# A change to a kernel

A Trainium2 kernel in raw Bass. Each change is traced through the code before it is run; then its result is given, and at the end why.

## The inputs

From the reference program:

~~~python
D_MODEL = 1024
BATCH = 1
SEQ = 256
DEPTH = 2
N_A_LAYERS = DEPTH // 2
N_B_LAYERS = DEPTH - N_A_LAYERS
RET_HEADS = 4
RET_QK_DIM = D_MODEL // RET_HEADS
RET_V_DIM = 2 * RET_QK_DIM
RET_CHUNK = 128
RET_THETA = 10000.0
RET_IN_WIDTH = 2 * RET_HEADS * RET_QK_DIM + 2 * RET_HEADS * RET_V_DIM
DIFF_HEADS = 8
DIFF_HEAD_DIM = D_MODEL // (2 * DIFF_HEADS)
DIFF_V_DIM = 2 * DIFF_HEAD_DIM
ROPE_THETA = 500000.0
ROPE_DIM = DIFF_HEAD_DIM // 4
Q_BLOCK = 128
PEER_HEADS = 8
PEER_N_KEYS = 128
PEER_N_EXPERTS = PEER_N_KEYS * PEER_N_KEYS
PEER_KEY_DIM = 256
PEER_TOPK = 16
PEER_CHUNK = 128
DN_ALPHA = (2 * DEPTH) ** 0.25
DN_BETA = (8 * DEPTH) ** -0.25
LN_EPS = 1e-5
DEPTH_2 = 1
CHUNK = 64
D_A = D_MODEL // 2
N_A = 64
H_A = D_A // N_A
LORA_W = max(32, int(round(1.8 * D_A ** 0.5 / 32)) * 32)
LORA_A = max(32, int(round(1.8 * D_A ** 0.5 / 32)) * 32)
LORA_G = max(32, int(round(0.6 * D_A ** 0.8 / 32)) * 32)
LNX_EPS = 64e-5
D_B = D_MODEL // 2
HD_B = 64
def setup_inputs(seed=0):
    out = dict(first_inputs(seed))
    for name, value in second_inputs(seed + 1).items():
        if name != "x":
            out[name + "_2"] = value
    return out
def setup_inputs(seed=0):
    import zlib
    import numpy as np
    out = dict(_drawn_inputs(seed))
    spreads = {}
    factors = {'diff_subln_g': 6.605,
     'rwkv_w_up_2': 8.0,
     'rwkv_a0_2': 5.395,
     'rwkv_k_k_2': 4.751,
     'rwkv_k_a_2': 3.59,
     'rwkv_lnx_g_2': 4.011,
     'rwkv_lnx_b_2': 8.0,
     'fox_q_norm_2': 7.01,
     'fox_k_norm_2': 7.829,
     'ffn2_norm_2': 3.04}
    for name, (base, spread) in spreads.items():
        noise = np.random.default_rng([zlib.crc32(name.encode()), seed]).standard_normal(out[name].shape)
        drawn = base * np.exp(spread * noise) if base else spread * noise
        out[name] = __import__('jax').numpy.asarray(drawn.astype(out[name].dtype))
    for name, factor in factors.items():
        out[name] = (out[name] * factor).astype(out[name].dtype)
    return out
~~~

## The kernel

This version passes the check below. Parts that the changes do not touch are left out, as marked.

~~~python
import math
from contextlib import ExitStack
import numpy as np
import concourse.bass as bass
from concourse import mybir
F32 = mybir.dt.float32
U32 = mybir.dt.uint32
FR = mybir.dt.float32r
ALU = mybir.AluOpType
ACT = mybir.ActivationFunctionType
AX = mybir.AxisListType.X
T = 256
DM = 1024
UNIT = 1024
NR = 4
NH = 3
ALPHA = 4.0 ** 0.25
LN_EPS = 1e-5
LNX_EPS = 64e-5
RMS_EPS = 1e-6
NEG = -1e30
ACT_ONEHOTS = 3
LAM_INIT = 0.8 - 0.6 * math.exp(-0.3)
COLS = {}
# ... lines 25 to 29 left out
NCOL = _n
CON = {}
_n = 0
for _name, _w in (("ident", 128), ("iota", 128), ("causal", 256), ("dcos", 16), ("dsin", 16), ("mhalf", 8),
                  ("bdones", 128), ("eye2", 64)):
    CON[_name] = _n
    _n += _w
NCON = _n
RT = 512 + 512 + 4 * 384
MK = 64 * 9
class Queue:
    def __init__(self, sem, chain):
        self.sem, self.chain = sem, chain
        self.n = 0
        self.ops = []
        self.free = False
    def put(self, fn, waits, sig=True):
        waits = list(waits)
        if self.chain and self.n and not self.free:
            waits.append((self.sem, self.n))
        if sig:
            self.n += 1
        self.ops.append((waits, fn, self.sem if sig else None))
        return (self.sem, self.n)
    def emit(self, eng):
        seen = {}
        for waits, fn, sem in self.ops:
            for s, v in waits:
                if seen.get(s.name, 0) < v:
                    seen[s.name] = v
                    eng.wait_ge(s, v)
            ins = fn(eng)
            if sem is not None:
                ins.then_inc(sem, 1)
class Elem(Queue):
    def tt(self, out, a, b, op, *w):
        return self.put(lambda e: e.tensor_tensor(out, a, b, op), w)
    def ts(self, out, a, s1, s2, op0, op1, *w):
        if s2 is None:
            return self.put(lambda e: e.tensor_scalar(out, a, s1, None, op0), w)
        return self.put(lambda e: e.tensor_scalar(out, a, s1, s2, op0, op1), w)
    def stt(self, out, a, s, b, op0, op1, *w):
        return self.put(lambda e: e.scalar_tensor_tensor(out=out, in0=a, scalar=s, in1=b, op0=op0, op1=op1), w)
    def copy(self, out, a, *w):
        return self.put(lambda e: e.tensor_copy(out, a), w)
    def set(self, out, v, *w):
        return self.put(lambda e: e.memset(out, v), w)
    def red(self, out, a, op, *w):
        return self.put(lambda e: e.tensor_reduce(out, a, AX, op), w)
    def recip(self, out, a, *w):
        return self.put(lambda e: e.reciprocal(out, a), w)
    def bn(self, out, a, *w):
        return self.put(lambda e: e.bn_stats(out, a), w)
    def bna(self, out, a, *w):
        return self.put(lambda e: e.bn_aggr(out, a), w)
    def max8(self, out, a, *w):
        return self.put(lambda e: e.max(out, a), w)
    def idx8(self, out, m, a, *w):
        return self.put(lambda e: e.max_index(out, m, a), w)
    def rep8(self, out, m, a, *w):
        return self.put(lambda e: e.match_replace(out, m, a, -3e38), w)
    def scan(self, out, a, b, *w):
        return self.put(lambda e: e.tensor_tensor_scan(out, a, b, 0.0, ALU.mult, ALU.add), w)
class Scalar(Queue):
    def act(self, out, a, f, *w, bias=0.0, scale=1.0, acc=None):
        if acc is None:
            return self.put(lambda e: e.activation(out, a, f, bias=bias, scale=scale), w)
        return self.put(lambda e: e.activation(out, a, f, bias=bias, scale=scale, accum_out=acc), w)
    def copy(self, out, a, *w):
        return self.put(lambda e: e.activation(out, a, ACT.Copy), w)
class Tensor(Queue):
    def mark(self):
        return (self.sem, self.n)
    def mm(self, out, l, r, start, stop, *w, sig=False):
        return self.put(lambda e: e.matmul(out, l, r, start=start, stop=stop), w, sig)
    def tr(self, out, a, ident, *w, sig=False):
        return self.put(lambda e: e.transpose(out, a, ident), w, sig)
class Bank:
    def __init__(self, t):
        self.ap = t[:, :]
        self.free = ()
def b3(ap, shape, at):
    return ap.unsqueeze(at).broadcast_to(shape)
def program(nc, A, out, stop=99):
    ctx = ExitStack()
    with ctx:
        def sb(name, n):
            return ctx.enter_context(nc.sbuf_tensor(name, [128, n], F32))
        def sem(name):
            return ctx.enter_context(nc.semaphore(name))
        def both(name, n):
            at = -(-nc.sbuf_base // 32) * 32
            t = sb(name, n)
            return t, nc.alloc_sbuf_tensor_at(name + "_r", [128, n], FR, offset=at)
        def sbr(name, n):
            return ctx.enter_context(nc.sbuf_tensor(name, [128, n], FR))
        W, WF = both("W", 32768)
# ... lines 127 to 134 left out
        small = sb("small", 128)
        selT = sb("selT", 768)
        nselt = sb("nsel", 256)
        nsel = nselt[:, :]
        oht, ohr = both("oht", 2048)
        xT = xTr[:, :].rearrange("p (c t) -> p c t", c=8)
        x = xt[:, :].rearrange("p (a d) -> p a d", a=2)
        banks = [Bank(ctx.enter_context(nc.psum_tensor(f"ps{i}", [128, 512], F32))) for i in range(8)]
        PE = Tensor(sem("s_pe"), False)
        DV = Elem(sem("s_dve"), True)
        PL = Elem(sem("s_pool"), True)
        AC = Scalar(sem("s_act"), True)
        def C(name, w=None):
            o = CON[name]
            return con[:, o:o + (w or {"ident": 128, "iota": 128, "causal": 256, "dcos": 16, "dsin": 16,
                                       "mhalf": 8, "bdones": 128, "eye2": 64}[name])]
        ident = C("ident")
        def pc(name, i=0, rows=slice(0, 128)):
            return col[rows, COLS[name] + i:COLS[name] + i + 1]
        top = [0]
        def alloc(n, at=None):
            if at is not None:
                top[0] = at
            o = top[0]
            top[0] += n
            assert top[0] <= 32768, top[0]
            return W[:, o:o + n]
        def parts(chunks):
            o = top[0]
            alloc(chunks * 512)
            return WF[:, o:o + chunks * 512].rearrange("p (c t) -> p c t", c=chunks)
        nb = [0]
        pool = [list(range(8))]
        def bank():
            b = banks[pool[0][nb[0] % len(pool[0])]]
            nb[0] += 1
            return b
        def weave(parts):
            parts = [[g, list(p), 0] for g, p in parts]
            whole, at = pool[0], nb[0]
            while parts:
                for q in list(parts):
                    pool[0], nb[0] = q[1], q[2]
                    if next(q[0], "end") == "end":
                        parts.remove(q)
                    q[2] = nb[0]
            pool[0], nb[0] = whole, at
# ... lines 182 to 184 left out
        def load(pairs, *w):
            s = load_sems[nl[0]]
            nl[0] += 1
            for i, (o, a) in enumerate(pairs):
                def go(e, o=o, a=a):
                    e.dma_start(o, a).then_inc(s, 16)
                PL.ops.append((list(w) if i == 0 else [], go, None))
            return (s, 16 * len(pairs))
# ... lines 193 to 199 left out
        def as32(ap):
            return ap.bitcast(F32)
        def arrive(i):
            return (sem_ring[i % NR], 16 * (i // NR + 1))
        def split(i):
            if i in done or i >= len(plan) or plan[i][1]:
                return
            n = sum(not raw for _, raw in plan[:i]) % NH
            r, h, l = ring[i % NR][:, :], hi[n][:, :], lo[n][:, :]
            t = AC.copy(h, r, arrive(i), *([used[n]] if n in used else []))
            q = sub[0]
            t = q.tt(l, r, as32(h), ALU.subtract, t)
            released[i] = t
            done[i] = (n, t)
# ... lines 214 to 227 left out
        def to_T(src, nchunk, dst, waits):
            toks = []
            for c in range(0, nchunk, 2):
                b = bank()
                k = 0
                for j in range(2):
                    for tt in range(2):
                        t = PE.tr(b.ap[:, j * 256 + tt * 128:j * 256 + tt * 128 + 128], src(tt, c + j), ident,
                                  *(list(waits) + list(b.free) if k == 0 else []), sig=k == 3)
                        k += 1
# ... lines 238 to 242 left out
        def to_parts(src, nchunk, dst, waits, gain=None):
            for c in range(0, nchunk, 2):
                b = bank()
                k = 0
                for j in range(2):
                    for tt in range(2):
                        t = PE.tr(b.ap[:, j * 256 + tt * 128:j * 256 + tt * 128 + 128], src(tt, c + j), ident,
                                  *(list(waits) + list(b.free) if k == 0 else []), sig=k == 3)
                        k += 1
                pv = b.ap.rearrange("p (j t) -> p j t", j=2)
                if gain is None:
                    e = AC.copy(dst[:, c:c + 2, 0:256], pv, t)
                    e = DV.tt(dst[:, c:c + 2, 256:512], pv, as32(dst[:, c:c + 2, 0:256]), ALU.subtract, e)
                else:
                    for j in range(2):
                        e = AC.act(dst[:, c + j, 0:256], pv[:, j, :], ACT.Identity, t, scale=pc(gain, c + j))
                    for j in range(2):
                        e = DV.stt(dst[:, c + j, 256:512], pv[:, j, :], pc(gain, c + j),
                                   as32(dst[:, c + j, 0:256]), ALU.mult, ALU.subtract, e)
                b.free = (e,)
            return [e]
        def mat_t(src, waits):
            n, (h, l), arr = take(src)
            b = bank()
            for k in range(8):
                PE.mm(b.ap, h[:, k * 128:k * 128 + 128], xT[:, k, :], k == 0, False,
                      *((arr, *waits, *b.free) if k == 0 else ()))
                tok = PE.mm(b.ap[:, 0:256], l[:, k * 128:k * 128 + 128], xT[:, k, 0:256], False, k == 7, sig=k == 7)
            used[n] = tok
            return b, tok
        HS = [oht[:, 0:256], oht[:, 256:512]]
# ... lines 274 to 276 left out
        def halves(out, b, tok, *w):
            u = hn[0] % 2
            hn[0] += 1
            t = AC.copy(hs[u], b.ap[:, 256:512], tok, *hs_used[u])
            t = DV.tt(out, b.ap[:, 0:256], hs[u], ALU.add, t, *w)
            hs_used[u] = (t,)
            b.free = (t,)
            return t
        def mat_n(srcs, waits):
            bs = [bank(), bank()]
            for q, src in enumerate(srcs):
                n, (h, l), arr = take(src)
# ... lines 289 to 301 left out
        def mat_out(srcs, lhs, waits, prep=None):
            bs = [bank() for _ in range(4)]
            n_ = len(srcs)
            pt = prep(0) if prep else None
# ... lines 306 to 330 left out
        def rsqrt(outp, inp, n, scale, eps, *w):
            t = DV.ts(outp, inp, scale, eps, ALU.mult, ALU.add, *w)
            mh = C("mhalf", 1)
            shp = list(outp.shape)
            return PL.tt(outp, outp, mh.broadcast_to(shp) if len(shp) == 2 else b3(mh, shp, 1), ALU.pow, t)
        def layer_norm(bs, tok, gbtok):
# ... lines 337 to 345 left out
            for tt in range(2):
                DV.ts(x[:, tt, :], x[:, tt, :], rs_mv[:, tt, 0:1], rs_r[:, tt:tt + 1], ALU.subtract, ALU.mult, t)
                DV.tt(x[:, tt, :], x[:, tt, :], gbt[:, 0:1024], ALU.mult, gbtok)
                t = DV.tt(x[:, tt, :], x[:, tt, :], gbt[:, 1024:2048], ALU.add)
            return t
        def rms(xs, xtok):
            for tt in range(2):
                t = AC.act(xs[:, tt, :], x[:, tt, :], ACT.Square, xtok, acc=rs_s[:, tt:tt + 1])
            t = rsqrt(rs_r, rs_s, 2, 1.0 / DM, RMS_EPS, t)
            for tt in range(2):
                t = DV.ts(xs[:, tt, :], x[:, tt, :], rs_r[:, tt:tt + 1], None, ALU.mult, None, t)
            return t
        def gb_load(i, *w):
            return load([(gbt[:, 0:1024], prow(2 * i, 1024)), (gbt[:, 1024:2048], prow(2 * i + 1, 1024))], *w)
        def prow(r, n):
            return A["prow"][r:r + 1, 0:n].broadcast_to([128, n])
        def flow():
            ld0 = load([(con[:, :], A["con"]), (x, A["x"].rearrange("(a p) d -> p a d", p=128)), (col[:, :], A["pcol"])])
            tabs = alloc(RT, 0)
            ldr = load([(tabs, A["rtab"])])
            xtok = to_parts(lambda tt, c: x[:, tt, c * 128:c * 128 + 128], 8, xT, [ld0])
            def retention(xtok):
                CS, SC = tabs[:, 0:512], tabs[:, 512:1024]
                masks = tabs[:, 1024:].rearrange("p (h n) -> p h n", h=4)
                qk = [alloc(512) for _ in range(2)]
                m1, m2 = alloc(512), alloc(512)
                sT = alloc(384)
                v = [alloc(512) for _ in range(2)]
                sg = [alloc(512) for _ in range(2)]
                yn = [alloc(512) for _ in range(2)]
                st, mv, rr = alloc(12), alloc(4), alloc(2)
                xq = [alloc(512) for _ in range(2)]
                ygT = parts(16)
                ptok = None
                for h in range(4):
                    for z in range(2):
                        for j in range(2):
                            b, t = mat_t(A["ret_qk"][(h * 2 + z) * 2 + j], xtok)
                            halves(xq[z][:, j * 256:j * 256 + 256], b, t)
                        DV.tt(m1, xq[z], CS, ALU.mult, ldr)
                        DV.tt(m2, xq[z], SC, ALU.mult)
                        DV.tt(qk[z][:, 0:256], m1[:, 0:256], m1[:, 256:512], ALU.subtract)
                        qt = DV.tt(qk[z][:, 256:512], m2[:, 0:256], m2[:, 256:512], ALU.add)
                    bs, t = mat_n([A["ret_vg"][h * 8 + j] for j in range(4)], xtok)
                    for tt in range(2):
                        vt = AC.copy(v[tt], bs[tt].ap, t)
                        bs[tt].free = (vt,)
                    b = bank()
                    q, k = qk
                    for c in range(2):
                        PE.mm(b.ap[:, 0:256], k[:, c * 256:c * 256 + 128], q[:, c * 256:c * 256 + 256], c == 0, c == 1,
                              *((qt, *b.free) if c == 0 else ()))
                    for c in range(2):
                        t = PE.mm(b.ap[:, 256:384], k[:, c * 256 + 128:c * 256 + 256], q[:, c * 256 + 128:c * 256 + 256],
                                  c == 0, c == 1, sig=c == 1)
                    st_t = DV.tt(sT, b.ap[:, 0:384], masks[:, h, :], ALU.mult, t)
                    b.free = (st_t,)
                    bs, t = mat_n([A["ret_vg"][h * 8 + 4 + j] for j in range(4)], xtok)
                    for tt in range(2):
                        gt = AC.act(sg[tt], bs[tt].ap, ACT.Silu, t, *([ptok] if ptok else []))
                        bs[tt].free = (gt,)
                    ys = [bank(), bank()]
                    PE.mm(ys[0].ap, sT[:, 0:128], v[0], True, True, st_t, vt, *ys[0].free)
                    PE.mm(ys[1].ap, sT[:, 128:256], v[0], True, False, *ys[1].free)
                    t = PE.mm(ys[1].ap, sT[:, 256:384], v[1], False, True, sig=True)
                    for tt in range(2):
                        DV.bn(st[:, tt * 6:tt * 6 + 6], ys[tt].ap, t)
                        DV.bna(mv[:, tt * 2:tt * 2 + 2], st[:, tt * 6:tt * 6 + 6])
                    mvv = mv.rearrange("p (a s) -> p a s", a=2)
                    r = rsqrt(rr, mvv[:, :, 1], 2, 1.0, LN_EPS)
                    for tt in range(2):
                        d = DV.ts(yn[tt], ys[tt].ap, mv[:, tt * 2:tt * 2 + 1], rr[:, tt:tt + 1], ALU.subtract, ALU.mult, r)
                        ys[tt].free = (d,)
                        ptok = DV.tt(yn[tt], yn[tt], sg[tt], ALU.mult, gt)
                    if h == 3:
                        gbtok = gb_load(0, gt)
                    yt = to_parts(lambda tt, c: yn[tt][:, c * 128:c * 128 + 128], 4, ygT[:, h * 4:h * 4 + 4, :], [ptok])
                bs, t = mat_out([A["ret_out"][i] for i in range(16)], lambda k: ygT[:, k, :], yt)
                return layer_norm(bs, t, gbtok)
            xn = retention(xtok)
            def peer_flow(l, xn, gbi):
                xtok = to_parts(lambda tt, c: x[:, tt, c * 128:c * 128 + 128], 8, xT, [xn])
                Wv = W[:, :].rearrange("p (a t) -> p a t", t=256)
                A0 = 64
                qT = alloc(4096, A0 * 256).rearrange("p (c t) -> p c t", c=16)
                sc = [alloc(2048) for _ in range(2)]
                scw = alloc(2048)
                cand = alloc(2048)
                cw = alloc(256)
                s16 = alloc(256)
                i16f = alloc(256)
                topv, ev = alloc(128), alloc(128)
                jf = [alloc(128) for _ in range(2)]
                ssum, rinv = alloc(8), alloc(8)
                picks = [[alloc(128) for _ in range(3)] for _ in range(2)]
                i16u, posu, ju = alloc(256).bitcast(U32), alloc(128).bitcast(U32), alloc(128).bitcast(U32)
                for i in range(16):
                    b, t = mat_t(A["peer_q"][l * 16 + i], xtok)
                    qt = halves(qT[:, i, :], b, t)
                kt = [take(A["peer_k"][l * 2 + j], True) for j in range(2)]
                for tt in range(2):
                    for g in range(4):
                        b = bank()
                        for j in range(4):
                            hp = g * 4 + j
                            at = (hp % 8) * 128
                            t = PE.mm(b.ap[:, j * 128:j * 128 + 128], qT[:, hp, tt * 128:tt * 128 + 128],
                                      kt[hp // 8][1][:, at:at + 128], True, True,
                                      *((qt, kt[hp // 8][2], *b.free) if j == 0 else ()), sig=j == 3)
                        e = AC.copy(sc[tt][:, g * 512:g * 512 + 512], b.ap, t)
                        b.free = (e,)
                for i, _, _ in kt:
                    released[i] = t
                sctok = e
                ut = [oht[:, 512:768], oht[:, 768:1024]]
                utt = [(), ()]
                late = []
                def u_unit(i):
                    b, t = mat_t(A["peer_u"][l * 128 + i], xtok)
                    t = halves(ut[i % 2], b, t, *utt[i % 2])
                    e = gelu()
                    late.append((i, t))
                    return e
                def gelu():
                    e = None
                    if late:
                        i, t = late.pop()
                        e = AC.act(Wv[:, i, :], ut[i % 2], ACT.Gelu_apprx_tanh, t)
                        utt[i % 2] = (e,)
                    return e
                res = {}
                def topk():
                    for tt in range(2):
                        s = sc[tt].rearrange("p (c n) -> p c n", c=16)
                        sw = scw.rearrange("p (c n) -> p c n", c=16)
                        for c in range(16):
                            o = c * 16
                            DV.max8(s16[:, o:o + 8], s[:, c, :], sctok)
                            DV.idx8(i16u[:, o:o + 8], s16[:, o:o + 8], s[:, c, :])
                            DV.rep8(sw[:, c, :], s16[:, o:o + 8], s[:, c, :])
                            yield
                            DV.max8(s16[:, o + 8:o + 16], sw[:, c, :])
                            DV.idx8(i16u[:, o + 8:o + 16], s16[:, o + 8:o + 16], sw[:, c, :])
                            yield
                        DV.copy(i16f, i16u)
                        yield
                        sv = s16.rearrange("p (h z n) -> p h z n", h=8, z=2)
                        iv = i16f.rearrange("p (h z n) -> p h z n", h=8, z=2)
                        c4 = cand.rearrange("p (h i j) -> p h i j", h=8, i=16)
                        for h in range(8):
                            DV.tt(c4[:, h], b3(sv[:, h, 0, :], [128, 16, 16], 2), b3(sv[:, h, 1, :], [128, 16, 16], 1), ALU.add)
                            if h % 2:
                                yield
                        for h in range(8):
                            ch = cand[:, h * 256:h * 256 + 256]
                            o = h * 16
                            DV.max8(topv[:, o:o + 8], ch)
                            DV.idx8(posu[:, o:o + 8], topv[:, o:o + 8], ch)
                            DV.rep8(cw, topv[:, o:o + 8], ch)
                            yield
                            DV.max8(topv[:, o + 8:o + 16], cw)
                            DV.idx8(posu[:, o + 8:o + 16], topv[:, o + 8:o + 16], cw)
                            yield
                        tv = topv.rearrange("p (h k) -> p h k", h=8)
                        e3 = ev.rearrange("p (h k) -> p h k", h=8)
                        t = DV.tt(e3, tv, tv[:, :, 0:1].broadcast_to([128, 8, 16]), ALU.subtract)
                        t = AC.act(ev, ev, ACT.Exp, t)
                        yield
                        DV.red(ssum, e3, ALU.add, t)
                        DV.recip(rinv, ssum)
                        DV.tt(picks[tt][2].rearrange("p (h k) -> p h k", h=8), e3, b3(rinv, [128, 8, 16], 2), ALU.mult)
                        for z in range(2):
                            if z == 0:
                                DV.ts(ju, posu, 4, None, ALU.logical_shift_right, None)
                            else:
                                DV.ts(ju, posu, 15, None, ALU.bitwise_and, None)
                            DV.copy(jf[z], ju)
                            yield
                            eq = cand.rearrange("p (k j) -> p k j", j=16)
                            DV.tt(eq, b3(jf[z], [128, 128, 16], 2), b3(C("iota")[:, 0:16], [128, 128, 16], 1), ALU.is_equal)
                            yield
                            for h in range(8):
                                eh = eq[:, h * 16:h * 16 + 16, :]
                                DV.tt(eh, eh, b3(iv[:, h, z, :], [128, 16, 16], 1), ALU.mult)
                                if h % 2:
                                    yield
                            res["topk"] = DV.red(picks[tt][z], eq, ALU.add)
                            yield
                steps = topk()
                for i in range(64):
                    for _ in range(3):
                        next(steps, None)
                    u_unit(i)
                assert next(steps, "end") == "end"
                sv3 = selT[:, :].rearrange("p (z t) -> p z t", z=3)
                for tt in range(2):
                    b = bank()
                    for z in range(3):
                        t = PE.tr(b.ap[:, z * 128:z * 128 + 128], picks[tt][z], ident,
                                  *((res["topk"], *b.free) if z == 0 else ()), sig=z == 2)
                    DV.copy(sv3[:, :, tt * 128:tt * 128 + 128],
                            b.ap[:, 0:384].rearrange("p (z t) -> p z t", z=3), t)
                    selt = DV.ts(nsel[:, tt * 128:tt * 128 + 128], b.ap[:, 0:128], -1.0, None, ALU.mult, None)
                    b.free = (selt,)
                for i in range(64, 128):
                    u_unit(i)
                e = gelu()
                oh = [z[:, q * 1024:q * 1024 + 1024].rearrange("p (s z n) -> p s z n", s=4, z=2)
                      for z in (oht[:, :], xTt[:, :]) for q in range(2)]
                iota = C("iota")
                DV.free = True
                oused = [(e, PE.mark())] * 4
                prods = {}
                for g in range(64 + 2):
                    if g < 64:
                        p = g % 4
                        for s in range(4):
                            tk = g * 4 + s
                            tb = DV.ts(oh[p][:, s, 1, :], iota, sv3[:, 1, tk:tk + 1], sv3[:, 2, tk:tk + 1],
                                       ALU.is_equal, ALU.mult, selt, *oused[p])
                            if s < ACT_ONEHOTS:
                                ta = AC.act(oh[p][:, s, 0, :], iota, ACT.Abs, selt, *oused[p], bias=nsel[:, tk:tk + 1])
                                ta = AC.act(oh[p][:, s, 0, :], oh[p][:, s, 0, :], ACT.Relu, bias=1.0, scale=-1.0)
                            else:
                                tb = DV.ts(oh[p][:, s, 0, :], iota, sv3[:, 0, tk:tk + 1], None, ALU.is_equal, None)
                        b = bank()
                        for s in range(4):
                            t = PE.mm(b.ap[:, s * 128:s * 128 + 128], oh[p][:, s, 1, :], oh[p][:, s, 0, :], True, True,
                                      *((ta, tb, *b.free) if s == 0 else ()), sig=s == 3)
                        oused[p] = (t,)
                        prods[g] = (b, t)
                    if g >= 2:
                        b, t = prods[g - 2]
                        wg = Wv[:, :, (g - 2) * 4:(g - 2) * 4 + 4]
                        gt = DV.tt(wg, wg, b.ap.rearrange("p (s a) -> p a s", s=4), ALU.mult, t, e)
                        b.free = (gt,)
                gbtok = gb_load(gbi, prods[63][1])
                ohp = ohr[:, :].rearrange("p (s t) -> p s t", s=4)
                prep_used.clear()
                AC.free = True
                def prep(k):
                    v = ohp[:, k % 4, :]
                    t = AC.copy(v[:, 0:256], Wv[:, k, :], gt, *([prep_used[k % 4]] if k >= 4 else [prods[63][1]]))
                    return DV.tt(v[:, 256:512], Wv[:, k, :], as32(v[:, 0:256]), ALU.subtract, t)
                bs, t = mat_out([A["peer_v"][l * 128 + i] for i in range(128)], lambda k: ohp[:, k % 4, :], [gt], prep)
                DV.free = False
                AC.free = False
                return layer_norm(bs, t, gbtok)
            if stop > 1:
                xn = peer_flow(0, xn, 1)
            def softmax(b, kw, mask, s, p, mx, ss, t, *w):
                bv = b.ap.rearrange("p (m k) -> p m k", m=2)[:, :, 0:kw]
                d = DV.tt(s[:, :, 0:kw], bv, b3(mask, [128, 2, kw], 1), ALU.add, t, *w)
                b.free = (d,)
                DV.red(mx, s[:, :, 0:kw], ALU.max)
                d = DV.ts(mx, mx, -0.125, None, ALU.mult, None)
                for m in range(2):
                    a = AC.act(p[:, m, 0:kw], s[:, m, 0:kw], ACT.Exp, d, bias=mx[:, m:m + 1], scale=0.125,
                               acc=ss[:, m:m + 1])
                return a
            def diff(xn, gbi):
                lamt = alloc(256, 0)
                lp = alloc(128)
                ls = alloc(8)
                sub = alloc(128)
                lt = load([(lamt, prow(12, 256)), (sub, prow(11, 128))], xn)
                xtok = to_parts(lambda tt, c: x[:, tt, c * 128:c * 128 + 128], 8, xT, [xn])
                lv = lamt.rearrange("p (a b n) -> p a b n", a=2, b=2)
                DV.tt(lp.rearrange("p (a n) -> p a n", a=2), lv[:, :, 0, :], lv[:, :, 1, :], ALU.mult, lt)
                d = DV.red(ls[:, 0:2], lp.rearrange("p (a n) -> p a n", a=2), ALU.add)
                a = AC.act(ls[:, 2:4], ls[:, 0:2], ACT.Exp, d)
                DV.tt(ls[:, 4:5], ls[:, 3:4], ls[:, 2:3], ALU.subtract, a)
                nlam_t = DV.ts(ls[:, 5:6], ls[:, 4:5], -LAM_INIT, None, ALU.add, None)
                nlam = ls[:, 5:6]
                nat = [alloc(2048).rearrange("p (a d) -> p a d", a=2) for _ in range(3)]
                names = ["diff_q", "kv_k", "kv_v"]
                for z in range(3):
                    for nbk in range(2):
                        bs, t = mat_n([A[names[z]][nbk * 4 + j] for j in range(4)], xtok)
                        for tt in range(2):
                            e = AC.copy(nat[z][:, tt, nbk * 512:nbk * 512 + 512], bs[tt].ap, t)
# ... lines 627 to 650 left out
                def heads(tt, h0, ob):
# ... lines 652 to 657 left out
                    for h in range(h0, h0 + 4):
                        b = bank()
                        t = PE.mm(b.ap[:, 0:kw], qT[0:64, h, tt * 128:tt * 128 + 128], kT[0:64, h, 0:kw], True, True,
                                  *qkt, *b.free, sig=True)
# ... lines 662 to 667 left out
                        DV.tt(ss[:, 3:4], ss[:, 3:4], nlam, ALU.mult)
                        DV.ts(at[:, 0:kw], p[:, 0, 0:kw], ss[:, 2:3], None, ALU.mult, None, *trt)
                        d = DV.stt(at[:, 0:kw], p[:, 1, 0:kw], ss[:, 3:4], at[:, 0:kw], ALU.mult, ALU.add)
                        b = bank()
                        for kb in range(tt + 1):
                            t = PE.tr(b.ap[:, kb * 128:kb * 128 + 128], at[:, kb * 128:kb * 128 + 128], ident,
                                      *((d, *b.free) if kb == 0 else ()), sig=kb == tt)
                        trt = (t,)
# ... lines 676 to 689 left out
                for tt in range(2):
                    ov = o[:, tt, :].rearrange("p (h d) -> p h d", h=8)
                    DV.tt(sq[:, tt, :], o[:, tt, :], o[:, tt, :], ALU.mult, oc)
                    DV.red(rr[:, tt, :], sq[:, tt, :].rearrange("p (h d) -> p h d", h=8), ALU.add)
                    t = rsqrt(rr[:, tt, :], rr[:, tt, :], 8, 1.0 / 128, LN_EPS)
                    DV.tt(ov, ov, b3(rr[:, tt, :], [128, 8, 128], 2), ALU.mult, t)
# ... lines 696 to 711 left out
                def cut(i, d):
                    a = AC.copy(hid[:, i, 0:256], t2[i % 2], d)
                    return DV.tt(hid[:, i, 256:512], t2[i % 2], as32(hid[:, i, 0:256]), ALU.subtract, a)
# ... lines 715 to 735 left out
            def mixer(xn):
# ... lines 737 to 739 left out
                BD = [alloc(2048, 0 if i == 0 else None).rearrange("p (u n) -> p u n", u=16) for i in range(5)]
                bon, gT, eL = alloc(1024), alloc(1024), alloc(1024)
                base = top[0]
                P = alloc(14 * 256).rearrange("p (c t) -> p c t", c=14)
                U = [alloc(514).rearrange("p (c t) -> p c t", c=2) for _ in range(2)]
# ... lines 745 to 749 left out
                FOX = 32768 - 3072
                assert top[0] <= FOX
                fnat.append(alloc(1024, FOX).rearrange("p (a d) -> p a d", a=2))
                fqT = alloc(1024).rearrange("p (c t) -> p c t", c=4)
                fkT = alloc(1024).rearrange("p (c t) -> p c t", c=4)
                mkp = eL[:, 0:MK]
                hs[:] = [tmp[:, 512:768], tmp[:, 768:1024]]
                nrm, wf = selT[:, 0:128], selT[:, 128:192]
                fz = [oht[0:8, 1536:1792], oht[0:8, 1792:2048], selT[0:8, 192:448], selT[0:8, 448:704]]
                c4 = lambda z: z.rearrange("p (c t) -> p c t", c=4)
                ldu = load([(upt[0:64, :], A["wup"]), (gpt[0:96, :], A["gup"])])
# ... lines 761 to 767 left out
                ut = [None, None]
                res = {}
                g4 = lambda z, g: z[:, g * 512:g * 512 + 512]
                un = lambda z, i: z[:, i * 128:i * 128 + 128]
                def rwkv():
# ... lines 773 to 786 left out
                    for c in range(0, 4, 2):
                        b = bank()
                        for j in range(2):
                            t = PE.mm(b.ap[:, j * 256:j * 256 + 256], upt[0:32, (c + j) * 128:(c + j) * 128 + 128],
# ... lines 791 to 793 left out
                        b.free = (e,)
                        b = bank()
                        for j in range(2):
                            t = PE.mm(b.ap[:, j * 256:j * 256 + 256], upt[32:64, (c + j) * 128:(c + j) * 128 + 128],
# ... lines 798 to 800 left out
                        b.free = (e,)
                        b = bank()
                        for j in range(2):
                            t = PE.mm(b.ap[:, j * 256:j * 256 + 256], gpt[0:96, (c + j) * 128:(c + j) * 128 + 128],
                                      P[0:96, 13, :], True, True, *(b.free if j == 0 else ()), sig=j == 1)
                        e = AC.copy(c4(gT)[:, c:c + 2, :], b.ap.rearrange("p (j t) -> p j t", j=2), t)
                        b.free = (e,)
                    DV.ts(lgd, lgd, -math.exp(-0.5), None, ALU.mult, None, e)
                    DV.scan(Lc, rst, lgd)
                    d = DV.tt(eP, Lc, lgd, ALU.subtract)
# ... lines 811 to 814 left out
                    for c in range(4):
                        DV.ts(c4(kk)[:, c, :], k_[:, c, :], pc("kk", c), None, ALU.mult, None)
                    d = DV.tt(tmp, kk, kk, ALU.mult)
                    yield
                    for c in range(0, 4, 2):
                        b = bank()
                        for j in range(2):
                            t = PE.mm(b.ap[:, j * 256:j * 256 + 256], C("bdones"), c4(tmp)[:, c + j, :], True, True,
                                      *((d, *b.free) if j == 0 else ()), sig=j == 1)
                        d2 = DV.ts(c4(kn)[:, c:c + 2, :], b.ap.rearrange("p (j t) -> p j t", j=2), 1e-24, None, ALU.max, None, t)
                        b.free = (d2,)
                    a = AC.act(kn, kn, ACT.Sqrt, d2)
# ... lines 827 to 829 left out
                    for c in range(4):
                        DV.ts(c4(kk)[:, c, :], c4(av)[:, c, :], 1.0, pc("ka", c), ALU.subtract, ALU.mult)
                        DV.stt(c4(kk)[:, c, :], c4(kk)[:, c, :], 1.0, k_[:, c, :], ALU.add, ALU.mult)
                    for c in range(4):
                        d = DV.stt(c4(tmp)[:, c, :], r_[:, c, :], pc("rk", c), c4(kk)[:, c, :], ALU.mult, ALU.mult)
                    for c in range(0, 4, 2):
                        b = bank()
                        for j in range(2):
                            t = PE.mm(b.ap[:, j * 256:j * 256 + 256], C("bdones"), c4(tmp)[:, c + j, :], True, True,
# ... lines 839 to 856 left out
                    LT = alloc(2048, base)
                    MT, BT, KT = alloc(2048), alloc(2048), alloc(2048)
                    X, XT = alloc(2048), alloc(2048)
                    CT, T1 = alloc(1024), alloc(1024)
                    Vs = alloc(1024)
                    res["o"] = alloc(1024)
                    assert top[0] <= FOX
                    h2 = lambda z, g: z[:, (g % 2) * 512:(g % 2) * 512 + 512]
                    uh = lambda z, i: z[:, (i % 8) * 128:(i % 8) * 128 + 128]
# ... lines 866 to 870 left out
                    def prod(lhs, rhs, g, *w):
                        b = bank()
                        for j in range(4):
                            t = PE.mm(b.ap[:, j * 128:j * 128 + 128], lhs(g * 4 + j), rhs(g * 4 + j), True, True,
                                      *((*w, *b.free) if j == 0 else ()), sig=j == 3)
                        return b, t
                    for g in range(4):
# ... lines 878 to 883 left out
                        DV.tt(v8(g4(X, g)), v8(b.ap), mm8(2), ALU.mult, t)
                        x0 = DV.tt(v4(g4(X, g)), v4(g4(X, g)), mm4(ident), ALU.add)
                        b.free = (x0,)
                        DV.tt(v8(g4(XT, g)), v8(g4(LT, g)), mm8(3), ALU.mult)
                        x0 = DV.tt(v4(g4(XT, g)), v4(g4(XT, g)), mm4(ident), ALU.add)
                    for lev in range(5):
                        for gp in (0, 2):
# ... lines 891 to 908 left out
                    for g in range(2):
                        b = bank()
                        for j in range(8):
                            i = g * 8 + j
# ... lines 913 to 917 left out
                    for bdm in (bBD, kBD):
                        for g in range(4):
                            b = bank()
                            for j in range(4):
                                t = PE.tr(b.ap[:, j * 128:j * 128 + 128], bdm[:, g * 4 + j, :], ident,
                                          *(b.free if j == 0 else ()), sig=j == 3)
                            nt = AC.copy(bdm[:, g * 4:g * 4 + 4, :].rearrange("p u n -> p (u n)"), b.ap, t)
# ... lines 925 to 927 left out
                    S = sc_[:, 0:256].rearrange("p (c v) -> p c v", c=4)
                    R = sc_[:, 256:512].rearrange("p (c v) -> p c v", c=4)
                    SA = sc_[:, 512:768].rearrange("p (c v) -> p c v", c=4)
                    Y = sc_[:, 1024:2048]
# ... lines 932 to 934 left out
                    for n in range(4):
                        b = bank()
                        for c in range(4):
                            i = c * 4 + n
# ... lines 939 to 944 left out
                        b.free = (rt,)
                        b = bank()
                        for c in range(4):
                            t = PE.mm(b.ap[:, c * 64:c * 64 + 64], un(XT, c * 4 + n), R[:, c, :], True, True,
# ... lines 949 to 952 left out
                        if n < 3:
                            b = bank()
                            for c in range(4):
                                i = c * 4 + n
                                o = b.ap[:, c * 64:c * 64 + 64]
                                PE.mm(o, bBD[:, i, :], SA[:, c, :], True, False, *((sat, *b.free) if c == 0 else ()))
                                t = PE.mm(o, kBD[:, i, :], Vu(i), False, True, sig=c == 3)
                            by = bank()
                        for_y = bank() if n == 3 else by
                        for c in range(4):
                            i = c * 4 + n
# ... lines 964 to 971 left out
                        if n < 3:
# ... lines 973 to 977 left out
                            for c in range(4):
                                st_tok = DV.ts(S[:, c, :], S[:, c, :], pC[:, c * 4 + n:c * 4 + n + 1], None,
                                               ALU.mult, None)
                            b.free = (st_tok,)
# ... lines 982 to 984 left out
                    sq = sc_[:, 0:1024].rearrange("p (u v) -> p u v", u=16)
                    DV.red(mu, y3, ALU.add, yt)
                    DV.ts(mu, mu, 1.0 / 64, None, ALU.mult, None)
                    DV.tt(y3, y3, b3(mu, [128, 16, 64], 2), ALU.subtract)
                    DV.tt(sq, y3, y3, ALU.mult)
                    DV.red(va, sq, ALU.add)
                    t = rsqrt(va, va, 16, 1.0 / 64, LNX_EPS)
                    for h in range(2):
# ... lines 993 to 995 left out
                    for g in range(2):
                        b = bank()
                        for j in range(8):
                            t = PE.mm(b.ap[:, j * 64:j * 64 + 64], aBD[:, g * 8 + j, :], C("eye2"), True, True,
                                      *((yd, *b.free) if j == 0 else ()), sig=j == 7)
                        for j in range(2):
                            c = g * 2 + j
                            d = DV.ts(yT[:, c * 256:c * 256 + 256], b.ap[:, j * 256:j * 256 + 256], pc("lg", c), pc("lb", c),
                                      ALU.mult, ALU.add, t)
                        b.free = (d,)
                    DV.tt(yT, yT, bon, ALU.add)
                    res["y"] = (yT, DV.tt(yT, yT, gT, ALU.mult), yt)
                def fox():
                    sqf = oht[:, 0:512].rearrange("p (h d) -> p h d", h=8)
                    rr = sm[:, 96:104]
                    for z in range(3):
                        bs, t = mat_n([A["in_fox"][z * 4 + j] for j in range(4)], xtok)
                        yield
                        for tt in range(2):
                            e = AC.copy(fnat[z][:, tt, :], bs[tt].ap, t)
                            bs[tt].free = (e,)
                            if z < 2:
                                nv = fnat[z][:, tt, :].rearrange("p (h d) -> p h d", h=8)
                                DV.tt(sqf, nv, nv, ALU.mult, e)
                                DV.red(rr, sqf, ALU.add)
                                t2 = rsqrt(rr, rr, 8, 1.0 / 64, RMS_EPS)
                                DV.tt(nv, nv, b3(rr, [128, 8, 64], 2), ALU.mult, t2)
                                yield
                                nd = DV.tt(nv, nv, b3(nrm[:, z * 64:z * 64 + 64], [128, 8, 64], 1), ALU.mult, fl)
                    b = bank()
                    for k in range(16):
                        t = PE.mm(b.ap[0:8, 0:256], wf[:, k // 2 * 8:k // 2 * 8 + 8],
                                  as32(xT[:, k // 2, k % 2 * 256:k % 2 * 256 + 256]), k == 0, k == 15,
                                  *((fl, *b.free) if k == 0 else ()), sig=k == 15)
                    d = DV.ts(fz[0], b.ap[0:8, 0:256], pc("fb", 0, slice(0, 8)), None, ALU.add, None, t)
                    b.free = (d,)
                    yield
                    a = AC.act(fz[1], fz[0], ACT.Abs, d)
                    a = AC.act(fz[1], fz[1], ACT.Exp, scale=-1.0)
                    a = AC.act(fz[1], fz[1], ACT.Ln, bias=1.0)
                    DV.ts(fz[0], fz[0], 0.0, None, ALU.min, None, a)
                    DV.tt(fz[0], fz[0], fz[1], ALU.subtract, a)
                    DV.set(fz[2], 1.0)
                    DV.scan(fz[3], fz[2], fz[0])
                    DV.ts(fz[0], fz[3], 8.0, None, ALU.mult, None)
                    fd = DV.ts(fz[1], fz[3], -8.0, None, ALU.mult, None)
                    c8, nc8 = fz[0], fz[1]
                    tq = to_T(lambda tt, c: fnat[0][:, tt, c * 128:c * 128 + 128], 4, fqT, [nd, fd])
# ... lines 1044 to 1051 left out
                    pt = strd = ()
                    while "o" not in res:
                        yield
                    o = res["o"].rearrange("p (a d) -> p a d", a=2)
                    ob = banks[7]
                    for tt in range(2):
                        kw = 128 * (tt + 1)
                        mask = C("causal")[:, 256 - kw:256]
                        for hp in range(4):
                            b = bank()
                            t = (*qkt, *b.free)
                            for m_ in range(2):
                                h = hp * 2 + m_
                                ov = b.ap[:, m_ * 256:m_ * 256 + kw]
                                q = slice(m_ * 64, m_ * 64 + 64)
                                row = ident[0:8, h:h + 1]
                                PE.mm(ov, fqT[q, hp, tt * 128:tt * 128 + 128], fkT[q, hp, 0:kw], True, False, *t)
                                PE.mm(ov, row.broadcast_to([8, 128]), nc8[:, 0:kw], False, False, fd)
# ... lines 1070 to 1075 left out
                            d = DV.tt(s[:, :, 0:kw], p[:, :, 0:kw], b3(ss[:, 2:4], [128, 2, kw], 2), ALU.mult)
                            b = bank()
                            for m_ in range(2):
                                for kb in range(tt + 1):
                                    t = PE.tr(b.ap[:, m_ * 256 + kb * 128:m_ * 256 + kb * 128 + 128],
                                              s[:, m_, kb * 128:kb * 128 + 128], ident,
                                              *((d, *b.free) if m_ + kb == 0 else ()), sig=m_ == 1 and kb == tt)
                            strd = (t,)
# ... lines 1084 to 1096 left out
                        yield
                    res["oc"] = (o, oc)
                weave([(rwkv(), [0, 1, 2, 3]), (fox(), [4, 5, 6])])
                yT, d, yt = res["y"]
                o, oc = res["oc"]
                top[0] = base + 1024
                m = alloc(2048).rearrange("p (a d) -> p a d", a=2)
                gate = alloc(2048).rearrange("p (a d) -> p a d", a=2)
                def gates(name, *w):
                    for nbk in range(2):
                        bs, t = mat_n([A[name][nbk * 4 + j] for j in range(4)], [yt, *xtok])
                        for tt in range(2):
                            e = AC.act(gate[:, tt, nbk * 512:nbk * 512 + 512], bs[tt].ap, ACT.Sigmoid, t, *w)
                            bs[tt].free = (e,)
                    return e
# ... lines 1112 to 1124 left out
                oT = parts(4)
                assert top[0] <= base + 8192 + 4096
                tk = to_parts(lambda tt, c: o[:, tt, c * 128:c * 128 + 128], 4, oT, [oc])
                ge = gates("in_gb", md)
# ... lines 1129 to 1178 left out
        def _(eng):
            seen = {}
            for i, (src, _) in enumerate(tiles):
                if i >= NR:
                    s, v = released[i - NR]
                    if seen.get(s.name, 0) < v:
                        seen[s.name] = v
                        eng.wait_ge(s, v)
                eng.dma_start(ring[i % NR][:, :], src).then_inc(sem_ring[i % NR], 16)
            eng.wait_ge(xn[0], xn[1])
            eng.dma_start(out.rearrange("(a p) d -> p a d", p=128), x).then_inc(s_out, 16)
            eng.wait_ge(s_out, 16)
        @block.gpsimd
        def _(eng):
            seen = {}
            for waits, fn, sm_ in PL.ops:
                for s, v in waits:
                    if seen.get(s.name, 0) < v:
                        seen[s.name] = v
                        eng.wait_ge(s, v)
                ins = fn(eng)
                if sm_ is not None:
                    ins.then_inc(sm_, 1)
        @block.scalar
        def _(eng):
            AC.emit(eng)
        @block.vector
        def _(eng):
            DV.emit(eng)
        @block.tensor
        def _(eng):
            PE.emit(eng)
def tiles_t(w):
    n = w.shape[1]
    return w.reshape(8, 128, n // 128, 128).transpose(2, 1, 0, 3).reshape(n // 128, 128, UNIT)
def tiles_n(w):
    n = w.shape[1]
    return w.reshape(4, 2, 128, n // 512, 512).transpose(3, 0, 2, 1, 4).reshape(n // 128, 128, UNIT)
def tiles_o(w):
    return w.reshape(w.shape[0] // 128, 128, UNIT)
def constants():
    f = np.float32
    con = np.zeros((128, NCON), f)
    def put(name, a):
        con[:, CON[name]:CON[name] + a.shape[1]] = a
    p = np.arange(128)
    put("ident", np.eye(128, dtype=f))
    put("iota", np.tile(np.arange(128, dtype=f), (128, 1)))
    put("causal", np.concatenate([np.zeros((128, 128), f), np.where(p[None, :] <= p[:, None], 0, NEG).astype(f)], 1))
# ... lines 1228 to 1257 left out
    def lev(row, c, b):
        return same & (row // (2 * b) == c // (2 * b)) & ((row // b) % 2 == 1) & ((c // b) % 2 == 0)
# ... lines 1260 to 1289 left out
    def pc(name, a):
        a = a.reshape(-1, 128).T
        pcol[:, COLS[name]:COLS[name] + a.shape[1]] = a
# ... lines 1293 to 1312 left out
    def w13(a, b):
        c = np.stack([a.reshape(1024, 22, 128), b.reshape(1024, 22, 128)], 2).reshape(1024, 5632)
        return tiles_t(c)
# ... lines 1316 to 1334 left out
def kernel(stop=99, **inputs):
    import concourse.bacc as _bacc
    from concourse.bass_utils import run_bass_kernel_spmd as _run
    arrays = {k: np.ascontiguousarray(a) for k, a in layout({k: np.asarray(a) for k, a in inputs.items()}).items()}
    nc = _bacc.Bacc("TRN2", target_bir_lowering=False, num_devices=1)
    aps = {k: nc.dram_tensor(f"in_{k}", a.shape, mybir.dt.from_np(a.dtype), kind="ExternalInput").ap()
           for k, a in arrays.items()}
    out = nc.dram_tensor("out_0", (T, DM), F32, kind="ExternalOutput").ap()
    program(nc, aps, out, stop)
    r = _run(nc, [{f"in_{k}": a for k, a in arrays.items()}], core_ids=[0])
    return r.results[0]["out_0"].reshape(1, T, DM)
~~~

## The check

Each version is built for the chip and then run in the instruction-level simulator with its race detector on. The run must end, and the outputs must be finite and agree with the reference within bounds. A version can fail by a data race, a semaphore race, a deadlock, NaN or inf, wrong values, a read of memory that it has not written, or a refusal by the build. The simulator fills memory that was never written with NaN and refuses most reads of bytes that still belong to an earlier tile.

## Change 1, to the kernel above

~~~diff
--- before.py
+++ after.py
@@ -426,7 +426,7 @@
             def peer_flow(l, xn, gbi):
                 xtok = to_parts(lambda tt, c: x[:, tt, c * 128:c * 128 + 128], 8, xT, [xn])
                 Wv = W[:, :].rearrange("p (a t) -> p a t", t=256)
-                A0 = 64
+                A0 = 69
                 qT = alloc(4096, A0 * 256).rearrange("p (c t) -> p c t", c=16)
                 sc = [alloc(2048) for _ in range(2)]
                 scw = alloc(2048)
@@ -529,30 +529,28 @@
                                 DV.tt(eh, eh, b3(iv[:, h, z, :], [128, 16, 16], 1), ALU.mult)
                                 if h % 2:
                                     yield
-                            res["topk"] = DV.red(picks[tt][z], eq, ALU.add)
+                            d = DV.red(picks[tt][z], eq, ALU.add)
                             yield
-                steps = topk()
-                for i in range(64):
-                    for _ in range(3):
-                        next(steps, None)
-                    u_unit(i)
-                assert next(steps, "end") == "end"
-                sv3 = selT[:, :].rearrange("p (z t) -> p z t", z=3)
-                for tt in range(2):
                     b = bank()
                     for z in range(3):
                         t = PE.tr(b.ap[:, z * 128:z * 128 + 128], picks[tt][z], ident,
-                                  *((res["topk"], *b.free) if z == 0 else ()), sig=z == 2)
+                                  *((d, *b.free) if z == 0 else ()), sig=z == 2)
                     DV.copy(sv3[:, :, tt * 128:tt * 128 + 128],
                             b.ap[:, 0:384].rearrange("p (z t) -> p z t", z=3), t)
-                    selt = DV.ts(nsel[:, tt * 128:tt * 128 + 128], b.ap[:, 0:128], -1.0, None, ALU.mult, None)
-                    b.free = (selt,)
-                for i in range(64, 128):
+                    res["sel"] = DV.ts(nsel[:, tt * 128:tt * 128 + 128], b.ap[:, 0:128], -1.0, None, ALU.mult, None)
+                    b.free = (res["sel"],)
+                sv3 = selT[:, :].rearrange("p (z t) -> p z t", z=3)
+                steps = topk()
+                for i in range(128):
+                    for _ in range(1 + i % 2):
+                        end = next(steps, "end")
+                    assert i < A0 + 24 or end == "end"
                     u_unit(i)
                 e = gelu()
                 oh = [z[:, q * 1024:q * 1024 + 1024].rearrange("p (s z n) -> p s z n", s=4, z=2)
                       for z in (oht[:, :], xTt[:, :]) for q in range(2)]
                 iota = C("iota")
+                selt = res["sel"]
                 DV.free = True
                 oused = [(e, PE.mark())] * 4
                 prods = {}
~~~

### Trace

1. Hunks in order.
   - `A0 = 64` becomes 69, which moves the whole scratch area of `W` (qT, sc, scw, cand and the rest) up by 1280 floats per partition.
   - The last reduction in `topk` now binds `d` instead of `res["topk"]`.
   - The driver loop of 64 units with three steps each, its assert and the separate `tt` loop are removed. The transposes, the `sv3` copy and the `nsel` write move inside `topk`, at the end of each `tt`; their token is `res["sel"]`.
   - `sv3` is now bound before `steps = topk()`.
   - One loop of 128 units takes `1 + i % 2` steps each, with `assert i < A0 + 24 or end == "end"`.
   - `selt = res["sel"]` is bound before the one-hots.

2. Space, since `alloc` asserts `top[0] <= 32768`. The start is 69*256 = 17664. The additions are qT 4096, sc 4096, scw 2048, cand 2048, cw/s16/i16f 768, topv and ev 256, jf 256, ssum and rinv 16, picks 768, i16u 256, posu and ju 256. Their sum is 14864. The end is 32528 floats, or 130112 bytes of 131072. It fits, with 960 bytes left.

3. Map in 256-float slots of `Wv`: qT 69–84, sc[0] 85–92, sc[1] 93–100, scw 101–108, cand 109–116, cw 117, s16 118, i16f 119, topv/ev 120, jf 121, and the rest from 122 to just past the start of 127. Thus A0 + 24 = 93 is the first slot of sc[1].

4. Step count of `topk`. Per `tt` the yields are 32 in the `c` loop, 1 after `DV.copy(i16f, i16u)`, 4 for cand, 16 in the second max loop, 1 after the Exp, and 2*(1+1+4+1) = 14 in the `z` loop: 68. No yield follows the transposes, so call 69 runs the tail of tt=0 and then the first step of tt=1. Tt=1 ends its yields at call 136, and call 137 returns "end".

5. Does the assert hold? Units 0 and 1 take 1 and 2 calls, so after odd i there have been 3(i+1)/2 calls. After i=89 there are 135, after i=90 136, and at i=91 call 137 gives "end" and call 138 again "end", because an exhausted generator returns the default. At i=93 `end` is "end" and stays so to 127. Before 93 the left side holds. The assert does not fire.

6. Which slot does each trip overwrite? In `u_unit(i)` `gelu()` runs before `late.append((i, t))`, so it pops unit i-1 and writes `Wv[:, i-1, :]`, waiting on the vector token of `halves` for unit i-1. Does that token cover the scratch reads? `DV` is built with chain True and `DV.free` is not yet True, so each vector instruction waits on the previous one's completion count. A token therefore covers every vector instruction emitted before it.

7. Slots 69–84, qT. They are read by the score matmuls on PE. `e = AC.copy(sc[tt]..., b.ap, t)` waits on each group's last matmul, and the Trainium skill's TensorE page states that matmuls complete in program order. `AC` is chained, so the gelu of unit 69 comes after the last of those copies. The vector writes of qT precede the matmuls through `qt`. Closed by that copy's `t`.

8. Slots 85–92, sc[0]. Its reads are in calls 1–32, which end at i=21 (3*22/2 = 33). Unit 85's `halves` token is emitted at i=85. Ordered, with a wide margin.

9. Slots 93 and up. Unit 93's token is emitted at i=93, while `topk` ended at i=91, so sc[1], scw, cand and the smaller buffers have had every vector access before it. The scalar access to `ev` is on the same chained queue as the gelus. The PE reads of `picks` (slots 122–125) are awaited by `DV.copy(sv3..., t)`, whose successors include unit 93's token. No live byte is overwritten.

10. Can the gelu writes now land in something else that is live in slots 64–68? They hold floats 16384–17663. Retention's `ygT` ends at 17298: 2560 for tabs, 6546 for the working buffers and 8192 for the parts. Its last reader is `mat_out`, before `layer_norm` and the `xn` wait. Part of `mat_out` and `layer_norm` is left out, but slots 0–63 already lie over that region with the same ordering, and qT formerly began at 16384. The peer chain from `xtok` on follows `xn`, which is the last vector token of the norm. Nothing new is exposed.

11. The moved transposes share banks with the weave of units. `bank()` rotates over eight banks and the first transpose waits on `(d, *b.free)`. The outputs use columns 0–383 of a 512-column bank, and the old owner's `free` token is set before its turn ends. `mat_t` takes its bank and emits its whole accumulation group in one call, so no transpose falls inside a group. After the transposes `b.free = (res["sel"],)` is set with no yield between, and the chained copy and multiply both precede that token. Bank collisions between PE and the vector engine are therefore ordered by semaphore.

12. Neighbours and waits. The removed `res["topk"]` wait covered both `tt` at once. Now `d` for tt covers `picks[tt][0]`, `[1]` (reductions) and `[2]` (the earlier product), since all are earlier vector instructions on the chain. For tt=1 the picks are other buffers, so tt=0's transposes are not disturbed by tt=1. The next step's `max8` writes `s16`, which PE does not read.

13. Could PE blocking on `d` lock up? `d` depends on earlier vector instructions only, among them `halves` of earlier units, whose scalar copies and matmuls were emitted before, and the Exp, which waits on an earlier vector token. Every wait is on a token already emitted. Weight tiles wait on `released` entries of earlier tiles; `take` is left out but is called in the same tile order. No cycle appears.

14. Names. Inside `topk`, `d`, `b`, `t` and `z` are locals; `t` is also assigned there by the Exp. `sv3` is a closure variable bound before the first `next`. `res["sel"]` exists by i=91 and is read after the loop. `z` being reused for `range(3)` only rebinds a finished loop variable.

15. Early writes of `sv3` and `nsel`: tt=0 now writes `selT` and `nsel` near i=45, tt=1 at i=91. Neither lies in `W`, and the unit code uses only `oht` for its halves. Their first readers, the one-hots, wait on `selt`, which is tt=1's last vector token and covers tt=0 by the chain. The one-hots also wait on `oused = (e, PE.mark())`, with `e` the gelu of unit 127, so the reuse of `oht` and `xTt` stays ordered.

16. Weighing. The operands keep their engines: fp32 transposes to PSUM, then a vector copy and multiply from one PSUM input. The riskiest new access is the gelu over sc[1] and the picks before the one-hots; it is closed by the assert at 93 and the vector chain behind `halves`. No fault was found, so the forecast is that this version passes; the residue of doubt lies in the left-out `take`.

Verdict before the run: it passes the check (chance of passing: 93 in 100).

### Result

The version read memory that it had not written, or went out of bounds.

~~~text
RuntimeError: Attempt to read data for sbuf tensor nsel (id: 25) accessed memory that's uninitialized
~~~

## Trying a fix

The message names the SBUF tensor nsel, 256 columns, read before it was written. In topk the body of `for tt in range(2):` is indented 24 spaces, but the lines that change 1 moved in, from `b = bank()` to `b.free = (res["sel"],)`, have 20. They therefore stand after the loop and run once, in call 137, with tt left at 1. Only `nsel[:, 128:256]` and the matching columns of sv3 are written. The first one-hot has tk = 0 and reads `bias=nsel[:, tk:tk+1]` in the half that nothing writes. Its wait on selt cannot help. Steps 4 and 15 of the trace placed a tail in tt=0 that does not exist. A repair must run transposes, sv3 copy and nsel write for both tt. Indenting the block does that where the change meant it; sv3 has the same hole and is mended with it.

~~~diff
--- before.py
+++ after.py
@@ -532,12 +532,12 @@
                             d = DV.red(picks[tt][z], eq, ALU.add)
                             yield
-                    b = bank()
-                    for z in range(3):
-                        t = PE.tr(b.ap[:, z * 128:z * 128 + 128], picks[tt][z], ident,
-                                  *((d, *b.free) if z == 0 else ()), sig=z == 2)
-                    DV.copy(sv3[:, :, tt * 128:tt * 128 + 128],
-                            b.ap[:, 0:384].rearrange("p (z t) -> p z t", z=3), t)
-                    res["sel"] = DV.ts(nsel[:, tt * 128:tt * 128 + 128], b.ap[:, 0:128], -1.0, None, ALU.mult, None)
-                    b.free = (res["sel"],)
+                        b = bank()
+                        for z in range(3):
+                            t = PE.tr(b.ap[:, z * 128:z * 128 + 128], picks[tt][z], ident,
+                                      *((d, *b.free) if z == 0 else ()), sig=z == 2)
+                        DV.copy(sv3[:, :, tt * 128:tt * 128 + 128],
+                                b.ap[:, 0:384].rearrange("p (z t) -> p z t", z=3), t)
+                        res["sel"] = DV.ts(nsel[:, tt * 128:tt * 128 + 128], b.ap[:, 0:128], -1.0, None, ALU.mult, None)
+                        b.free = (res["sel"],)
                 sv3 = selT[:, :].rearrange("p (z t) -> p z t", z=3)
                 steps = topk()
~~~

Both halves of nsel and sv3 are now written, tt=0 in call 69 at unit 45 and tt=1 in call 137 at unit 91. No yield is added, so the assert from unit 93 on still holds, and the 32528 floats of W are unchanged. The new risk is one more bank taken among the units; its b.free wait and the vector chain order it, and every awaited token is emitted earlier. A second fault could hide behind the one-hots, which is unlikely. Chance of passing: 94 in 100.

The patched version passed the check.

The pass confirms that both halves of `nsel` and `sv3` are written before the one-hots; the patched version was not run on a chip. The patch cures the fault and gives up nothing of the change: the tt=0 transposes now run among the units, as intended. "nsel, 256 columns" joins two sources: the message prints the name, the 256 is in `nselt = sb("nsel", 256)`. No other printed place shows the same slip.

## Why change 1 failed

The rule that decides the case comes from the code: every column read through `tk` from 0 to 255 must be written first, and a wait on `selt` covers only writes that were emitted. A chip would be harmed: groups 0 to 31, tokens 0 to 127, would select from whatever those columns hold. A chip was not run. Before the change, the separate `for tt in range(2):` around these lines protected them.

The trace in hindsight. Step 15 went wrong: "tt=0 now writes `selT` and `nsel` near i=45, tt=1 at i=91." Step 1 ("at the end of each `tt`") and step 4 ("call 69 runs the tail of tt=0") already assumed that the block was inside the loop. No step compared indentations, although the hunk shows `b = bank()` shallower than the `yield` above it, and the kernel listing prints the loop header at that same level.

The tt=0 transposes of step 12 do not exist in the failing version, and step 15's "tt=1's last vector token and covers tt=0 by the chain" covers a write never emitted. Call 69 there only starts tt=1. The block has no yield, so the totals stand: 68 yields per `tt`, and "end" at call 137, reached at i=91. The space sum of 32528 floats and the slot map also recount correctly.

Step 16 looked in the wrong places: neither the gelu over sc[1] and the picks nor the left-out `take` was at fault. The patched version, with the block in the loop, behaves as steps 4, 12 and 15 described, and it passed with the assert and the slot layout unchanged.

To carry over. When a change moves a loop body under another loop or into another function, compare the moved lines' indentation with the new loop header, and list the index values for which each write is really emitted against the columns read later. A satisfied wait on a token of the chained vector queue shows that the writes emitted up to that token finished; it says nothing of a write that was never emitted.
